# A change to a kernel

A Trainium2 kernel in Tile for eight cores. Each change is traced through the code before it is run; then its result is given, and at the end why.

## The inputs

From the reference program:

~~~python
D_MODEL = 1024
BATCH = 1
SEQ = 1024
DEPTH = 1
CHUNK = 64
Q_BLOCK = 128
SB_HEADS = 8
SB_HEAD_DIM = 64
SB_WIDTH = SB_HEADS * SB_HEAD_DIM
DA_HEADS = 4
DA_HEAD_DIM = 64
DA_V_DIM = 2 * DA_HEAD_DIM
DA_QK_WIDTH = DA_HEADS * 2 * DA_HEAD_DIM
DA_V_WIDTH = DA_HEADS * DA_V_DIM
D_FF = 2816
N_SUB = 3
EPS = 1e-6
NEG = -1e30
IN_SIZES = (SB_WIDTH, SB_WIDTH, SB_WIDTH, DA_QK_WIDTH, DA_QK_WIDTH, DA_V_WIDTH, D_MODEL, D_MODEL)
IN_WIDTH = sum(IN_SIZES)
IN_SPLITS = tuple(int(v) for v in np.cumsum(IN_SIZES)[:-1])
kernel_name = "hybrid_stickbreak_diffattn_macaron_block"
_drawn_inputs = setup_float32
def setup_float32(seed: int = 0) -> dict:
    key = jax.random.key(0)
    ks = jax.random.split(key, 24)
    f32 = jnp.float32
    def dense(k, shape, fan_in):
        return jax.random.normal(k, shape, f32) * fan_in ** -0.5
    L, D, F = DEPTH, D_MODEL, D_FF
    return {
        "x": jax.random.normal(ks[0], (BATCH, SEQ, D), f32),
        "c": jax.random.normal(ks[1], (BATCH, D), f32),
        "w_ada": dense(ks[2], (L, D, N_SUB * 3 * D), D),
        "b_ada": 0.01 * jax.random.normal(ks[3], (L, N_SUB * 3 * D), f32),
        "norm_pre": 1.0 + 0.05 * jax.random.normal(ks[4], (L, N_SUB, D), f32),
        "norm_post": 1.0 + 0.05 * jax.random.normal(ks[5], (L, N_SUB, D), f32),
        "ffn1_w_gate": dense(ks[6], (L, D, F), D),
        "ffn1_w_up": dense(ks[7], (L, D, F), D),
        "ffn1_w_down": dense(ks[8], (L, F, D), F),
        "w_in": dense(ks[9], (L, D, IN_WIDTH), D),
        "da_lambda_q1": 0.1 * jax.random.normal(ks[10], (L, DA_HEAD_DIM), f32),
        "da_lambda_k1": 0.1 * jax.random.normal(ks[11], (L, DA_HEAD_DIM), f32),
        "da_lambda_q2": 0.1 * jax.random.normal(ks[12], (L, DA_HEAD_DIM), f32),
        "da_lambda_k2": 0.1 * jax.random.normal(ks[13], (L, DA_HEAD_DIM), f32),
        "da_subln": 1.0 + 0.05 * jax.random.normal(ks[14], (L, DA_V_DIM), f32),
        "w_branch_sb": dense(ks[15], (L, SB_WIDTH, D), SB_WIDTH),
        "w_branch_da": dense(ks[16], (L, DA_V_WIDTH, D), DA_V_WIDTH),
        "w_out": dense(ks[17], (L, D, D), D),
        "ffn2_w_gate": dense(ks[18], (L, D, F), D),
        "ffn2_w_up": dense(ks[19], (L, D, F), D),
        "ffn2_w_down": dense(ks[20], (L, F, D), F),
    }
def setup_float32(seed=0):
    import zlib
    import numpy as np
    out = dict(_drawn_inputs(seed))
    spreads = {}
    factors = {'b_ada': 3.752,
     'da_lambda_q1': 198.08,
     'da_subln': 3.326,
     'da_lambda_q2': 40.2,
     'da_lambda_k2': 8.0}
    for name, (base, spread) in spreads.items():
        noise = np.random.default_rng([zlib.crc32(name.encode()), seed]).standard_normal(out[name].shape)
        drawn = base * np.exp(spread * noise) if base else spread * noise
        out[name] = __import__('jax').numpy.asarray(drawn.astype(out[name].dtype))
    for name, factor in factors.items():
        out[name] = (out[name] * factor).astype(out[name].dtype)
    return out
def setup_inputs():
    return {k: jnp.asarray(v).astype(jnp.bfloat16) for k, v in setup_float32(0).items()}
~~~

## The kernel

This version passes the check below.

~~~python
from contextlib import ExitStack
from concourse import mybir
import concourse.bass as bass
from concourse.masks import make_identity
bf = mybir.dt.bfloat16
f32 = mybir.dt.float32
i32 = mybir.dt.int32
A = mybir.AluOpType
AF = mybir.ActivationFunctionType
AX = mybir.AxisListType
EIGHT = ("core_a", "core_b", "hbm")
EPS = 1e-6
CH = [(0, 512), (512, 256), (768, 256)]
MT = [(0, 128), (128, 128), (256, 96)]
NC = len(CH)
TL = [t // 8 for _, t in CH]
TO = [t // 8 for t, _ in CH]
PARTS = [[(0, t)] for t in TL]
MM = 0.27
def input_shard_spec():
    return {
        "c": (None, EIGHT),
        "w_ada": (None, EIGHT, None),
        "ffn1_w_gate": (None, None, EIGHT),
        "ffn1_w_up": (None, None, EIGHT),
        "ffn1_w_down": (None, EIGHT, None),
        "ffn2_w_gate": (None, None, EIGHT),
        "ffn2_w_up": (None, None, EIGHT),
        "ffn2_w_down": (None, EIGHT, None),
    }
class Weaver:
    def __init__(self):
        self.now = 0.0
        self.tasks = []
        self.events = {}
    def spawn(self, prio, gen, at=0.0):
        self.tasks.append([at, prio, len(self.tasks), gen, None])
    def fire(self, name, delay=0.0):
        self.events[name] = self.now + delay
    def run(self):
        while self.tasks:
            for t in self.tasks:
                if t[4] is not None and t[4] in self.events:
                    t[0] = max(t[0], self.events[t[4]])
                    t[4] = None
            free = [t for t in self.tasks if t[4] is None]
            assert free, [t[4] for t in self.tasks]
            first = min(t[0] for t in free)
            self.now = max(self.now, first)
            t = min((t for t in free if t[0] <= self.now), key=lambda t: (t[1], t[2]))
            try:
                y = next(t[3])
            except StopIteration:
                self.tasks.remove(t)
                continue
            if isinstance(y, str):
                t[4] = y
            else:
                self.now += y[0]
                t[0] = self.now + y[1]
def kernel(tc, ins, outs):
    nc = tc.nc
    fin = [[nc.dram_tensor(f"fin{c}_{h}", [8 * tn, 1024], bf) for h, (_, tn) in enumerate(PARTS[c])] for c in range(NC)]
    wv_ = Weaver()
    fire = wv_.fire
    E = mybir.EngineType
    es = ExitStack()
    with es:
        es.enter_context(tc.manual_schedule(engines={E.PE, E.Activation, E.DVE, E.Pool, E.SP}))
        keep = es.enter_context(tc.sbuf_pool(name="keep", bufs=1))
        tmp = es.enter_context(tc.sbuf_pool(name="tmp", bufs=1))
        ps_mm = es.enter_context(tc.psum_pool(name="ps_mm", bufs=2))
        ps_sc = es.enter_context(tc.psum_pool(name="ps_sc", bufs=2))
        ps_ex = es.enter_context(tc.psum_pool(name="ps_ex", bufs=1))
        ps_sm = es.enter_context(tc.psum_pool(name="ps_sm", bufs=1))
        def sm_tile(shape, dt=f32):
            return ps_sm.tile(list(shape), dt, name="smt", tag="sm")
        def mm_tile(shape=(128, 512), dt=f32):
            return ps_mm.tile(list(shape), dt, name="mmt", tag="mm")
        def ex_tile(shape=(128, 512), dt=f32):
            return ps_ex.tile(list(shape), dt, name="ext", tag="ex")
        def sc_tile(shape=(128, 1024), dt=f32):
            return ps_sc.tile(list(shape), dt, name="sct", tag="sc")
        W = [keep.tile([128, 8, CH[c][1]], bf, name=f"W{c}") for c in range(NC)]
        Z = [keep.tile([128, 8, CH[c][1]], bf, name=f"Z{c}") for c in range(NC)]
        Y = [keep.tile([128, 8, 2 * TL[c]], bf, name=f"Y{c}") for c in range(NC)]
        YS = [keep.tile([128, 8, 2 * TL[c]], bf, name=f"YS{c}") for c in range(NC)]
        U1s = [keep.tile([128, 8, TL[c]], bf, name=f"U1s{c}") for c in range(NC)]
        U2s = [keep.tile([128, 8, TL[c]], bf, name=f"U2s{c}") for c in range(NC)]
        hT = [keep.tile([128, 8, TL[c]], f32, name=f"hT{c}") for c in range(NC)]
        md0s = keep.tile([128, 16], f32, name="md0s")
        md0 = keep.tile([128, 8, 16], f32, name="md0")
        md1s = keep.tile([128, 56], f32, name="md1s")
        md1 = keep.tile([128, 8, 56], f32, name="md1")
        cc = es.enter_context(
            tc.collective(
                replica_groups=[list(range(8))],
                shared_outs=[t[:] for t in (*W, *Z, *Y, md0, md1)] + [f[:, :] for g in fin for f in g],
                sems=2 + 4 * NC + 2 * sum(len(p) for p in PARTS),
            )
        )
        sems = list(cc.sems)
        def send(dst, src, **kw):
            s = sems.pop()
            inc = cc.remote_dma_broadcast_einops(dst, src, remote_sem=s, **kw)
            cc.wait_inc(s, inc, acquire=[dst])
        last = {}
        def mm(*a, **k):
            last["pe"] = nc.tensor.matmul(*a, **k)
            return last["pe"]
        def load(out, in_, gate=None):
            d = nc.sync.dma_start(out=out, in_=in_)
            if gate is not None:
                tc.add_manual_dep(
                    d.ins,
                    gate.ins.name,
                    mybir.DependencyInfo(mybir.DependencyClass.Sync, mybir.DependencyReason.DATA),
                    reason="bulk load behind the exchanges",
                )
        p1 = tc.sbuf_pool(name="p1", bufs=1)
        p1p = p1.__enter__()
        wada0 = p1p.tile([128, 2048], bf, name="wada0")
        wada1 = p1p.tile([128, 7168], bf, name="wada1")
        rows = p1p.tile([128, 128], bf, name="rows")
        half = keep.tile([128, 1], f32, name="half")
        nc.vector.memset(half[:], 0.5)
        nc.vector.memset(rows[96:128, :], 0.0)
        nc.sync.dma_start(out=rows[120:121, :], in_=ins["c"][0:1, :])
        nc.sync.dma_start(out=rows[0:72, :], in_=ins["b_ada"][0].rearrange("(a p) -> a p", p=128))
        nc.sync.dma_start(out=wada0[:], in_=ins["w_ada"][0, :, 0:2048])
        nc.sync.dma_start(out=rows[72:96, :], in_=ins["norm_pre"][0].rearrange("v (a p) -> (v a) p", p=128))
        nc.sync.dma_start(out=rows[96:120, :], in_=ins["norm_post"][0].rearrange("v (a p) -> (v a) p", p=128))
        xt = [p1p.tile([128, 2, 1024], bf, name=f"xt{i}") for i in range(4)]
        xs = [xt[i // 2][:, i % 2, :] for i in range(8)]
        def load_x(i):
            load(xt[i][:], ins["x"][0, 256 * i : 256 * i + 256, :].rearrange("(a p) f -> p a f", p=128))
        load_x(0)
        load_x(1)
        def ffn_tiles(n):
            wg = keep.tile([128, 8, 352], bf, name=f"wg{n}", tag="wg")
            wu = keep.tile([128, 8, 352], bf, name=f"wu{n}", tag="wu")
            wd = keep.tile([128, 3, 1024], bf, name=f"wd{n}", tag="wd")
            return wg, wu, wd
        def load_ffn(n, w, i, gate=None):
            if i < 2:
                v = ins[f"ffn{n}_w_{'gate' if i == 0 else 'up'}"][0].rearrange("(k p) f -> p k f", p=128)
                load(w[i][:], v, gate)
            else:
                d = ins[f"ffn{n}_w_down"][0]
                load(w[2][:, 0:2, :], d[0:256, :].rearrange("(k p) f -> p k f", p=128), gate)
                load(w[2][0:96, 2, :], d[256:352, :], gate)
        w1 = ffn_tiles(1)
        load_ffn(1, w1, 0)
        pid = nc.sync.partition_id()
        o64 = pid * 64
        o128 = (pid // 2) * 128
        warm = keep.tile([128, 1], f32, name="warm")
        nc.scalar.activation(warm[:], half[:], AF.Tanh)
        ident = keep.tile([128, 128], bf, name="ident")
        make_identity(nc, ident[:])
        def rsqrt(out, x, n):
            t = tmp.tile([128, n], f32, name="rs_t", tag="rs_s" if n <= 64 else "rs_l", bufs=2 if n <= 64 else 1)
            nc.vector.tensor_scalar(out.bitcast(i32), x.bitcast(i32), -0.5, 1597463007.0, A.mult, A.add)
            for _ in range(2):
                yield 0.0, 0.5
                nc.vector.tensor_tensor(t[:], out, out, A.mult)
                nc.vector.scalar_tensor_tensor(t[:], t[:], -0.5, x, A.mult, A.mult)
                nc.vector.scalar_tensor_tensor(out, t[:], 1.5, out, A.add, A.mult)
        prow = mm_tile((128, 128), bf)
        nc.tensor.transpose(prow[:], rows[:], ident[:])
        cols = keep.tile([128, 128], f32, name="cols")
        nc.vector.tensor_copy(cols[:], prow[:])
        cs = keep.tile([128, 1], f32, name="cs")
        csb = keep.tile([128, 1], bf, name="csb")
        nc.scalar.activation(cs[:], cols[:, 120:121], AF.Tanh, scale=0.5)
        nc.vector.scalar_tensor_tensor(cs[:], cs[:], 1.0, cols[:, 120:121], A.add, A.mult)
        nc.vector.tensor_scalar(csb[:], cs[:], 0.5, None, A.mult)
        pm = ex_tile((128, 16))
        for j in range(16):
            mm(pm[:, j : j + 1], wada0[:, 128 * j : 128 * j + 128], csb[:], start=True, stop=True)
        g0 = nc.vector.tensor_copy(md0s[:], pm[:])
        send(md0[:], md0s[:], repeat="R p v -> S p R v")
        load_ffn(1, w1, 1, g0)
        load_x(2)
        load_x(3)
        load_ffn(1, w1, 2)
        def warm_pe(n):
            p = sm_tile((128, 512))
            for _ in range(n):
                nc.tensor.matmul(p[:], ident[:], wada0[:, 0:512], start=True, stop=True)
        xsq = [p1p.tile([128, 1024], bf, name=f"xsq{j}") for j in range(2)]
        rsx = []
        pt_turn = [0]
        def pt_tile():
            pt_turn[0] += 1
            if pt_turn[0] % 2:
                return mm_tile((128, 512), bf)
            return sc_tile((128, 512), bf)
        def x_squares(h):
            tiles = [CH[h][0] // 128 + i for i in range(CH[h][1] // 128)]
            ms = keep.tile([128, 4], f32, name=f"ms{h}")
            rs = keep.tile([128, 4], f32, name=f"rs{h}")
            n = len(tiles)
            for i in range(n):
                x_ = xs[tiles[i]]
                if h or i % 2 == 0:
                    nc.scalar.activation(xsq[0][:], x_, AF.Square, scale=1.0 / 32, accum_out=ms[:, i : i + 1])
                else:
                    nc.vector.tensor_tensor_reduce(xsq[1][:], x_, x_, 1.0 / 1024, 0.0, A.mult, A.add, ms[:, i : i + 1])
            if h:
                yield 0.0, 2.5
            nc.vector.tensor_scalar(ms[:, 0:n], ms[:, 0:n], EPS, None, A.add)
            yield from rsqrt(rs[:, 0:n], ms[:, 0:n], n)
            yield 0.0, 0.5
            for i in range(n):
                x_ = xs[tiles[i]]
                if i == 2:
                    nc.scalar.activation(x_, x_, AF.Copy, scale=rs[:, i : i + 1])
                else:
                    nc.vector.tensor_scalar(x_, x_, rs[:, i : i + 1], None, A.mult)
        def x_transposes(h, f):
            t0, T = CH[h]
            pt = pt_tile()
            for i in range(T // 128):
                nc.tensor.transpose(
                    pt[:, 128 * i : 128 * i + 128], xs[t0 // 128 + i][:, 128 * f : 128 * f + 128], ident[:]
                )
            if f % 2:
                nc.scalar.activation(
                    W[h][:, f, :], pt[:, 0:T], AF.Identity, scale=a0[:, f : f + 1], bias=s0[:, f : f + 1]
                )
            else:
                nc.vector.tensor_scalar(W[h][:, f, :], pt[:, 0:T], a0[:, f : f + 1], s0[:, f : f + 1], A.mult, A.add)
        warm_pe(10)
        for _ in x_squares(0):
            pass
        red0 = keep.tile([128, 16], f32, name="red0")
        nc.vector.tensor_reduce(red0[:], md0[:].rearrange("p r v -> p v r"), AX.X, A.add)
        a0 = keep.tile([128, 8], f32, name="a0")
        s0 = keep.tile([128, 8], f32, name="s0")
        nc.vector.tensor_tensor(s0[:], red0[:, 0:8], cols[:, 0:8], A.add)
        nc.vector.tensor_tensor(a0[:], red0[:, 8:16], cols[:, 8:16], A.add)
        nc.vector.scalar_tensor_tensor(a0[:], a0[:], 1.0, cols[:, 72:80], A.add, A.mult)
        for f in range(8):
            x_transposes(0, f)
        onesD = keep.tile([128, 128], bf, name="onesD")
        onesV = keep.tile([128, 128], bf, name="onesV")
        negm = keep.tile([128, 128], bf, name="negm")
        tab = keep.tile([128, 8, 4], f32, name="tab")
        sel = keep.tile([128, 4], f32, name="sel")
        B = keep.tile([128, 1024], f32, name="B")
        lqk = keep.tile([128, 4, 64], bf, name="lqk")
        subln = keep.tile([128, 1], bf, name="subln")
        coef = keep.tile([128, 1], f32, name="coef")
        sub = keep.tile([128, 1], f32, name="sub")
        def prep():
            for c in range(1, NC):
                yield from x_squares(c)
                yield 0.0, 2.5
                for f in range(8):
                    x_transposes(c, f)
                    if f % 2:
                        yield 0.3, 1.2
                fire(f"W{c}")
        xo = p1p.tile([128, 1024], bf, name="xo")
        wq = keep.tile([128, 8, 128], bf, name="wq")
        wk = keep.tile([128, 8, 128], bf, name="wk")
        wv = keep.tile([128, 8, 192], bf, name="wv")
        wga = keep.tile([128, 8, 1024], bf, name="wga", tag="wga")
        wgd = keep.tile([128, 8, 1024], bf, name="wgd")
        win = ins["w_in"][0].rearrange("(k p) n -> p k n", p=128)
        D = {}
        def loads():
            yield 0.0, 1.0
            for c in range(NC):
                load(
                    xo[TO[c] : TO[c] + TL[c], :],
                    ins["x"][0, bass.ds(pid * TL[c] + CH[c][0], TL[c]), :],
                    last["pe"],
                )
            fire("xo", 4.0)
            for h in range(4):
                load(wada1[:, 1792 * h : 1792 * h + 1792], ins["w_ada"][0, :, 2048 + 1792 * h : 3840 + 1792 * h], last["pe"])
                yield 0.0, 1.6
            fire("wada1", 2.5)
            for dst, off in (
                (wk[:, :, 0:64], o64 + 512),
                (wk[:, :, 64:128], o64 + 2048),
                (wq[:, :, 0:64], o64),
                (wq[:, :, 64:128], o64 + 1536),
                (wv[:, :, 0:64], o64 + 1024),
            ):
                load(dst, win[:, :, bass.ds(off, 64)], last["pe"])
                yield 0.0, 1.8
            load(wv[:, :, 64:192], win[:, :, bass.ds(o128 + 2560, 128)], last["pe"])
            yield 0.0, 1.8
            for t, off in ((wga, 3072), (wgd, 4096)):
                for k in range(0, 8, 2):
                    load(t[:, k : k + 2, :], win[:, k : k + 2, off : off + 1024], last["pe"])
                    yield 0.0, 1.9
            yield "p2"
            for n, w in (("w_branch_sb", D["wsb"]), ("w_branch_da", D["wda"])):
                for k in range(0, 4, 2):
                    load(w[:, k : k + 2], ins[n][0].rearrange("(k p) f -> p k f", p=128)[:, k : k + 2], last["pe"])
                    yield 0.0, 1.9
            yield f"ffn1{NC - 1}"
            D["w2"] = ffn_tiles(2)
            for i in range(3):
                load_ffn(2, D["w2"], i, last["pe"])
                yield 0.0, 2.5
            fire("w2", 2.0)
            yield "gA1"
            D["wo"] = keep.tile([128, 8, 1024], bf, name="wo", tag="wga")
            for k in range(0, 8, 2):
                load(
                    D["wo"][:, k : k + 2],
                    ins["w_out"][0].rearrange("(k p) f -> p k f", p=128)[:, k : k + 2],
                    last["pe"],
                )
            fire("wo", 4.0)
        def consts():
            nc.vector.memset(onesD[:], 1.0 / 1024)
            nc.vector.memset(onesV[:], 1.0 / 128)
            for j, n in enumerate(("da_lambda_q1", "da_lambda_k1", "da_lambda_q2", "da_lambda_k2")):
                nc.gpsimd.dma_start(out=lqk[:, j, :], in_=ins[n][0:1, :].to_broadcast([128, 64]))
            nc.gpsimd.dma_start(out=subln[:], in_=ins["da_subln"][0].rearrange("(p o) -> p o", o=1))
            yield 0.0, 0.0
            nc.gpsimd.memset(negm[:], 0.0)
            nc.gpsimd.affine_select(
                out=negm[:], in_=negm[:], compare_op=A.is_gt, fill=-1e30, base=0, pattern=[[1, 128]], channel_multiplier=-1
            )
            for r in range(8):
                nc.gpsimd.memset(tab[:, r, 0:1], -8.0 * 2.0 ** (-2.0 * (r // 2 + 1)))
                nc.gpsimd.memset(tab[:, r, 1:2], float(r % 2))
                nc.gpsimd.memset(tab[:, r, 2:3], float(1 - r % 2))
            nc.gpsimd.memset(tab[:, :, 3:4], 0.0)
            nc.gpsimd.iota(B[:].bitcast(i32), pattern=[[1, 1024]], base=-896, channel_multiplier=-1)
            yield 0.0, 6.0
            vpid = nc.vector.partition_id()
            nc.vector.tensor_copy(sel[:], tab[:, bass.ds(vpid, 1), :].rearrange("p o f -> p (o f)"))
            nc.scalar.activation(B[:], B[:].bitcast(i32), AF.Abs)
            yield 0.0, 1.5
            nc.vector.tensor_scalar(B[:], B[:], sel[:, 0:1], None, A.mult)
            nc.vector.memset(B[0:64, 960:1024], -8e30)
            lt = keep.tile([128, 64], f32, name="lt")
            ls = keep.tile([128, 2], f32, name="ls")
            for j in range(2):
                nc.vector.tensor_tensor_reduce(
                    lt[:], lqk[:, 2 * j, :], lqk[:, 2 * j + 1, :], 1.0, 0.0, A.mult, A.add, ls[:, j : j + 1]
                )
            yield 0.0, 1.0
            le = keep.tile([128, 2], f32, name="le")
            nc.scalar.activation(le[:], ls[:], AF.Exp)
            lam = keep.tile([128, 1], f32, name="lam")
            nc.vector.tensor_tensor(lam[:], le[:, 0:1], le[:, 1:2], A.subtract)
            nc.vector.tensor_scalar(lam[:], lam[:], 0.2, sel[:, 1:2], A.add, A.mult)
            nc.vector.tensor_tensor(coef[:], sel[:, 2:3], lam[:], A.subtract)
            nc.vector.tensor_scalar(sub[:], subln[:], 0.8, None, A.mult)
            fire("consts", 0.5)
        def own():
            yield "xo"
            px = ex_tile((128, 8, 128), bf)
            for f in range(8):
                nc.tensor.transpose(px[:, f, :], xo[:, 128 * f : 128 * f + 128], ident[:])
            for c in range(NC):
                nc.vector.tensor_copy(hT[c][:], px[:, :, TO[c] : TO[c] + TL[c]])
            yield 0.7, 0.0
        G, av, sv = [], [a0], [s0[:]]
        def modul():
            yield "xo"
            yield "wada1"
            pm1 = ex_tile((128, 56))
            for j in range(56):
                mm(pm1[:, j : j + 1], wada1[:, 128 * j : 128 * j + 128], csb[:], start=True, stop=True)
            nc.vector.tensor_copy(md1s[:], pm1[:])
            send(md1[:], md1s[:], repeat="R p v -> S p R v")
            yield 3.0, 4.0
            mdb = keep.tile([128, 56], f32, name="mdb")
            nc.vector.tensor_reduce(mdb[:], md1[:].rearrange("p r v -> p v r"), AX.X, A.add)
            nc.vector.tensor_tensor(mdb[:], mdb[:], cols[:, 16:72], A.add)
            def vec(v):
                return mdb[:, 8 * (v - 2) : 8 * (v - 2) + 8]
            for i in range(3):
                g = keep.tile([128, 8], f32, name=f"G{i}")
                nc.vector.scalar_tensor_tensor(
                    g[:], vec(3 * i + 2), 0.5, cols[:, 96 + 8 * i : 104 + 8 * i], A.mult, A.mult
                )
                G.append(g)
            for i in (1, 2):
                a = keep.tile([128, 8], f32, name=f"a{i}")
                nc.vector.scalar_tensor_tensor(
                    a[:], vec(3 * i + 1), 1.0, cols[:, 72 + 8 * i : 80 + 8 * i], A.add, A.mult
                )
                av.append(a)
                sv.append(vec(3 * i))
            fire("mod", 2.0)
        def swap():
            yield f"W{NC - 1}"
            yield "mod"
            p1.__exit__(None, None, None)
            p2 = es.enter_context(tc.sbuf_pool(name="p2", bufs=1, reuse_waits="tile"))
            D["p2"] = p2
            D["wsb"] = p2.tile([128, 4, 1024], bf, name="wsb")
            D["wda"] = p2.tile([128, 4, 1024], bf, name="wda")
            D["QT"] = p2.tile([128, 1024], bf, name="QT")
            D["KT"] = p2.tile([128, 1024], bf, name="KT")
            D["V"] = p2.tile([128, 8, 256], bf, name="V")
            fire("p2")
        def bc8(v, n):
            return v.rearrange("p (f o) -> p f o", o=1).to_broadcast([128, 8, n])
        def bct(v, n, m=8):
            return v.rearrange("p (o t) -> p o t", o=1).to_broadcast([128, m, n])
        def ffn(n, c, rhs, need, dst):
            for e in need:
                yield e
            wg, wu, wd = w1 if n == 1 else D["w2"]
            T = CH[c][1]
            parts = PARTS[c] if n == 2 else [(0, TL[c])]
            cost = T / 512 * MM
            hs = []
            for m0, m in MT:
                pg = mm_tile()
                for k in range(8):
                    mm(pg[0:m, 0:T], wg[:, k, m0 : m0 + m], rhs(k), start=k == 0, stop=k == 7)
                    if k == 3 and T > 256:
                        yield 4 * cost, 0.0
                th = tmp.tile([128, T], f32, name="th", bufs=2)
                nc.scalar.activation(th[0:m], pg[0:m, 0:T], AF.Tanh, scale=0.5)
                nc.vector.scalar_tensor_tensor(th[0:m], th[0:m], 1.0, pg[0:m, 0:T], A.add, A.mult)
                yield (4 if T > 256 else 8) * cost, 0.0
                pu = sc_tile((128, 512)) if n == 1 or c else mm_tile()
                for k in range(8):
                    mm(pu[0:m, 0:T], wu[:, k, m0 : m0 + m], rhs(k), start=k == 0, stop=k == 7)
                    if k == 3 and T > 256:
                        yield 4 * cost, 0.0
                hh = tmp.tile([128, T], bf, name="hh", bufs=3)
                nc.vector.scalar_tensor_tensor(hh[0:m], th[0:m], 0.5, pu[0:m, 0:T], A.mult, A.mult)
                hs.append(hh)
                yield (4 if T > 256 else 8) * cost, 0.0
            tn = parts[0][1]
            nb = 512 // (8 * tn)
            S = keep.tile([128, len(parts), 8, 8, tn], bf, name="S", tag="S")
            for h, (lo, _) in enumerate(parts):
                for f0 in range(0, 8, nb):
                    odd = (f0 // nb) % 2
                    pd = (mm_tile if odd or (n == 2 and c == 0) else sc_tile)((128, nb, 8, tn))
                    for b in range(nb):
                        f = f0 + b
                        for k, (m0, m) in enumerate(MT):
                            mm(
                                pd[:, b],
                                wd[0:m, k, 128 * f : 128 * f + 128],
                                hs[k][0:m].rearrange("p (s t) -> p s t", s=8)[:, :, lo : lo + tn],
                                start=k == 0,
                                stop=k == 2,
                            )
                    o = S[:, h, :, f0 : f0 + nb, :]
                    src = pd[:].rearrange("p b s t -> p s b t")
                    if odd or n == 1:
                        nc.scalar.copy(o, src)
                    else:
                        nc.vector.tensor_copy(o, src)
                    yield 3 * MM * nb * tn / 64, 0.0
                d = dst[:] if len(parts) == 1 else dst[:, :, 8 * lo : 8 * lo + 8 * tn]
                send(d, S[:, h].rearrange("p s f t -> p s (f t)"), rearrange="R p S n -> S p R n")
                fire(f"F{n}{c}{h}", 1.2 + 2.9 * tn / 64)
            fire(f"ffn{n}{c}")
        def psum_sum(R, n):
            p = ex_tile()
            for r in range(8):
                mm(p[:, 0:n], ident[:], R[:, r], start=r == 0, stop=r == 7)
            return p
        def meansq_mm(sq, tl):
            pss = sm_tile((128, tl))
            for f in range(8):
                mm(pss[:], onesD[:], sq[:, f, :], start=f == 0, stop=f == 7)
            ms = tmp.tile([128, tl], f32, name="msq", tag="msq", bufs=2)
            nc.vector.tensor_scalar(ms[:], pss[:], EPS, None, A.add)
            rs = tmp.tile([128, tl], f32, name="rsq", tag="rsq", bufs=2)
            yield 0.2, 0.4
            yield from rsqrt(rs[:], ms[:], tl)
            yield 0.0, 0.5
            return rs
        def square(src, scale, tl):
            sq = tmp.tile([128, 8, tl], bf, name="sq", tag="sq", bufs=3)
            nc.scalar.activation(sq[:].rearrange("p f t -> p (f t)"), src, AF.Square, scale=scale)
            return sq
        def post(p, i, h, scale, tl, out, cost):
            n = 8 * tl
            yg = tmp.tile([128, 8, tl], f32, name="yg", tag="yg", bufs=2)
            sq = square(p[:, 0:n], scale, tl)
            nc.vector.tensor_tensor(
                yg[:], p[:, 0:n].rearrange("p (f t) -> p f t", f=8), bc8(G[i][:], tl), A.mult
            )
            yield cost, 1.0
            rs = yield from meansq_mm(sq, tl)
            nc.vector.tensor_tensor(yg[:], yg[:], bct(rs[:], tl), A.mult)
            nc.vector.tensor_tensor(out, h, yg[:], A.add)
            yield 0.0, 1.2
        def pre(i, c, dst):
            tl = TL[c]
            sq = square(hT[c][:].rearrange("p f t -> p (f t)"), 1.0, tl)
            ua = tmp.tile([128, 8, tl], f32, name="ua", tag="ua", bufs=2)
            nc.gpsimd.tensor_tensor(ua[:], hT[c][:], bc8(av[i][:], tl), A.mult)
            yield 0.0, 0.9
            rs = yield from meansq_mm(sq, tl)
            nc.vector.tensor_tensor(ua[:], ua[:], bct(rs[:], tl), A.mult)
            nc.vector.tensor_tensor(dst[:], ua[:], bc8(sv[i], tl), A.add)
            yield 0.0, 0.9
        def rhs0(c):
            return lambda k: W[c][:, k, :]
        def rhsg(t, c):
            v = t[:].rearrange("p r (f t) -> p r f t", f=8)
            return lambda k: v[:, :, k, :]
        def exchange1(c):
            yield f"F1{c}0"
            yield "mod"
            p = psum_sum(Z[c], 8 * TL[c])
            yield from post(p, 0, hT[c][:], 1.0, TL[c], hT[c][:], 8 * MM * TL[c] / 64)
            yield from pre(1, c, U1s[c])
            send(W[c][:], U1s[c][:].rearrange("p f t -> p (f t)"), repeat="R p n -> S p R n")
            fire(f"U1s{c}")
            fire(f"U1{c}", 1.2 + 2.9 * TL[c] / 64)
        TG = [[keep.tile([128, 8 * TL[c]], f32, name=f"tg{c}{b}") for b in range(2)] for c in range(NC)]
        def gates(c):
            yield f"U1s{c}"
            for br, w in enumerate((wga, wgd)):
                pg = mm_tile()
                tl = TL[c]
                for f in range(8):
                    for k in range(8):
                        mm(
                            pg[:, f * tl : (f + 1) * tl],
                            w[:, k, 128 * f : 128 * f + 128],
                            U1s[c][:, k, :],
                            start=k == 0,
                            stop=k == 7,
                        )
                nc.scalar.activation(TG[c][br][:], pg[:, 0 : 8 * tl], AF.Tanh, scale=0.5)
                if br == 0:
                    fire(f"gA{c}", 0.0)
                yield 2.4 * tl / 64, 0.0
            fire(f"g{c}")
        def attention(c):
            t0, T = CH[c]
            nr = 128 // TL[c]
            nq = T // 128
            yield f"U1{c}"
            yield "p2"
            yield "consts"
            if c:
                yield f"attn{c - 1}"
            p2, QT, KT, V = D["p2"], D["QT"], D["KT"], D["V"]
            u = rhsg(W[c], c)
            Wv = W[c][:].rearrange("p r (f t) -> p f r t", f=8)
            def u_copy(i):
                uc = p2.tile([128, 8, nr, TL[c]], bf, name="uc", tag="row", bufs=4)
                nc.vector.tensor_copy(uc[:], Wv[:, :, nr * i : nr * i + nr, :])
                return uc
            ucs = [u_copy(0)]
            for w, dst, eng in ((wk, KT, 0), (wq, QT, 1)):
                p = mm_tile()
                for k in range(8):
                    mm(p[:, 0:T], w[:, k, :], u(k), start=k == 0, stop=k == 7)
                if eng:
                    nc.scalar.copy(dst[:, t0 : t0 + T], p[:, 0:T])
                else:
                    nc.vector.tensor_copy(dst[:, t0 : t0 + T], p[:, 0:T])
                yield 8 * MM * T / 512, 0.0
            def v_proj(i):
                uc = ucs.pop()
                if i + 1 < nq:
                    ucs.append(u_copy(i + 1))
                p = mm_tile((128, 192))
                for k in range(8):
                    mm(p[:], uc[:, k].rearrange("p r t -> p (r t)"), wv[:, k, :], start=k == 0, stop=k == 7)
                kt = t0 // 128 + i
                nc.vector.tensor_scalar(V[:, kt, 0:64], p[:, 0:64], sel[:, 2:3], None, A.mult)
                nc.vector.tensor_scalar(V[:, kt, 64:128], p[:, 0:64], sel[:, 1:2], None, A.mult)
                nc.scalar.copy(V[:, kt, 128:256], p[:, 64:192])
            def scores(i):
                qt = t0 // 128 + i
                N = 128 * (qt + 1)
                qs = slice(128 * qt, 128 * qt + 128)
                pz = sc_tile()
                for n0 in range(0, N, 512):
                    n1 = min(N, n0 + 512)
                    end = n1 == N
                    mm(pz[:, n0:n1], QT[0:64, qs], KT[0:64, n0:n1], start=True, stop=not end, skip_group_check=True)
                    if end:
                        mm(pz[:, N - 128 : N], negm[:], ident[:], start=False, stop=True, skip_group_check=True)
                t = p2.tile([128, 1025], f32, name="t", bufs=2)
                nc.scalar.activation(t[:, 0:N], pz[:, 0:N], AF.Tanh, scale=0.0625)
                nc.gpsimd.tensor_scalar(t[:, 0:N], t[:, 0:N], -1.0, 1.0, A.mult, A.add)
                pd = sc_tile()
                for n0 in range(0, N, 512):
                    n1 = min(N, n0 + 512)
                    mm(pd[:, n0:n1], QT[64:128, qs], KT[64:128, n0:n1], start=True, stop=True)
                mx = tmp.tile([128, 1], f32, name="mx", bufs=3)
                nc.vector.tensor_tensor_reduce(
                    pd[:, 0:N], pd[:, 0:N], B[:, 1024 - N : 1024], 0.125, -3e38, A.add, A.max, mx[:]
                )
                nc.vector.tensor_scalar(mx[:], mx[:], -1.0, None, A.mult)
                pe = p2.tile([128, 1024], bf, name="pe", tag="row", bufs=4)
                sm = tmp.tile([128, 1], f32, name="sm", bufs=3)
                nc.scalar.activation(pe[:, 0:N], pd[:, 0:N], AF.Exp, bias=mx[:], accum_out=sm[:])
                nc.gpsimd.memset(t[:, N : N + 1], 1.0)
                rev = t[:, N - 1 :: -1]
                nc.vector.tensor_tensor_scan(rev, rev, half[:].to_broadcast([128, N]), 1.0, A.mult, A.mult)
                w = p2.tile([128, 1024], bf, name="w", tag="row", bufs=4)
                nc.gpsimd.tensor_tensor(w[:, 0:N], t[:, 1 : N + 1], t[:, 0:N], A.subtract)
                nc.vector.reciprocal(sm[:], sm[:])
                nc.vector.tensor_scalar(pe[:, 0:N], pe[:, 0:N], sm[:], coef[:], A.mult, A.mult)
                return w, pe
            def turn(i, src, a):
                nb = t0 // 128 + i + 1
                ptp = mm_tile((128, 8, 128), bf)
                for b in range(nb):
                    nc.tensor.transpose(ptp[:, b, :], src[:, 128 * b : 128 * b + 128], ident[:])
                wT = p2.tile([128, 8, 128], bf, name=f"wT{a}", bufs=1)
                nc.scalar.copy(wT[:, 0:nb, :], ptp[:, 0:nb, :])
                return wT
            def values(i, wTs):
                nb = t0 // 128 + i + 1
                po = sm_tile((128, 2, nr, TL[c]))
                for a, wT in wTs:
                    for b in range(nb):
                        mm(po[:, a], V[:, b, 128 * a : 128 * a + 128], wT[:, b, :], start=b == 0, stop=b == nb - 1)
                nc.vector.tensor_copy(
                    YS[c][:, nr * i : nr * i + nr, :].rearrange("p s (a t) -> p s a t", a=2),
                    po[:].rearrange("p a s t -> p s a t"),
                )
            def size(i):
                return (t0 // 128 + i + 1) / 8.0
            cur = scores(0)
            yield 1.2 * size(0), 0.0
            for i in range(nq):
                v_proj(i)
                yield 0.9, 0.0
            for i in range(nq):
                nxt = None
                if i + 1 < nq:
                    nxt = scores(i + 1)
                    yield 1.2 * size(i + 1), 2.0 * size(i) + 0.5
                else:
                    yield 0.0, 3.0
                wTs = []
                for a in (1, 0):
                    wTs.append((a, turn(i, cur[a], a)))
                    yield 0.65 * size(i) + 0.1, 0.0
                yield 0.0, 0.8
                values(i, wTs)
                yield 1.3 * size(i), 0.3
                cur = nxt
            send(Y[c][:], YS[c][:], rearrange="R p S n -> S p R n")
            fire(f"attn{c}")
            fire(f"Y{c}", 2.5)
        def mix(c):
            tl = TL[c]
            n = 8 * tl
            if c:
                yield f"mix{c - 1}"
            yield f"Y{c}"
            Yv = Y[c][:].rearrange("p (a b) n -> p a b n", b=2)
            ya = tmp.tile([128, 4, tl], bf, name="ya")
            yd = tmp.tile([128, 4, tl], f32, name="yd")
            nc.vector.tensor_tensor(yd[:], Yv[:, :, 0, tl:], Yv[:, :, 1, tl:], A.add)
            sq = tmp.tile([128, 4, tl], bf, name="sqd")
            nc.scalar.activation(sq[:], yd[:], AF.Square)
            nc.vector.tensor_tensor(ya[:], Yv[:, :, 0, 0:tl], Yv[:, :, 1, 0:tl], A.add)
            yield 0.0, 1.0
            pss = ex_tile()
            mm(pss[:, 0 : 4 * tl], onesV[:], sq[:].rearrange("p a t -> p (a t)"), start=True, stop=True)
            ms = tmp.tile([128, 4 * tl], f32, name="msd")
            nc.vector.tensor_scalar(ms[:], pss[:, 0 : 4 * tl], EPS, None, A.add)
            rs = tmp.tile([128, 4 * tl], f32, name="rsd")
            yield 0.1, 0.4
            yield from rsqrt(rs[:], ms[:], 4 * tl)
            yield 0.0, 0.5
            ydn = tmp.tile([128, 4, tl], bf, name="ydn")
            nc.vector.scalar_tensor_tensor(
                ydn[:], yd[:], sub[:], rs[:].rearrange("p (a t) -> p a t", a=4), A.mult, A.mult
            )
            yield f"g{c}"
            mg = tmp.tile([128, n], f32, name="mg")
            mgb = tmp.tile([128, 8, tl], bf, name="mgb")
            for br, (w, y) in enumerate(((D["wsb"], ya), (D["wda"], ydn))):
                tg = TG[c][br]
                pb = mm_tile()
                for f in range(8):
                    for k in range(4):
                        mm(
                            pb[:, f * tl : (f + 1) * tl],
                            w[:, k, 128 * f : 128 * f + 128],
                            y[:, k, :],
                            start=k == 0,
                            stop=k == 3,
                        )
                if br == 0:
                    nc.vector.scalar_tensor_tensor(mg[:], tg[:], 1.0, pb[:, 0:n], A.add, A.mult)
                    yield 1.2 * tl / 64, 1.0
                else:
                    nc.vector.scalar_tensor_tensor(tg[:], tg[:], 1.0, pb[:, 0:n], A.add, A.mult)
                    nc.vector.tensor_tensor(mgb[:].rearrange("p f t -> p (f t)"), mg[:], tg[:], A.add)
                    yield 1.2 * tl / 64, 1.5
            yield "wo"
            pz = ex_tile()
            for f in range(8):
                for k in range(8):
                    mm(
                        pz[:, f * tl : (f + 1) * tl],
                        D["wo"][:, k, 128 * f : 128 * f + 128],
                        mgb[:, k, :],
                        start=k == 0,
                        stop=k == 7,
                    )
            fire(f"mix{c}")
            yield from post(pz, 1, hT[c][:], 0.5, tl, hT[c][:], 2.4 * tl / 64)
            yield from pre(2, c, U2s[c])
            send(Z[c][:], U2s[c][:].rearrange("p f t -> p (f t)"), repeat="R p n -> S p R n")
            fire(f"U2{c}", 1.2 + 2.9 * TL[c] / 64)
        fins = [(c, h) for c in range(NC) for h in range(len(PARTS[c]))]
        def final(c, h):
            lo, tn = PARTS[c][h]
            n = 8 * tn
            yield f"F2{c}{h}"
            if c or h:
                yield f"fin{fins.index((c, h)) - 1}"
            src = W[c][:] if len(PARTS[c]) == 1 else W[c][:, :, 8 * lo : 8 * lo + n]
            p = psum_sum(src, n)
            hb = tmp.tile([128, 8, tn], bf, name="hb", tag="hb")
            yield from post(p, 2, hT[c][:, :, lo : lo + tn], 1.0, tn, hb[:], 8 * MM * tn / 64)
            pt = ex_tile((tn, 1024), bf)
            for f in range(8):
                nc.tensor.transpose(pt[:, 128 * f : 128 * f + 128], hb[:, f, :], ident[:])
            FS = tmp.tile([tn, 1024], bf, name="FS", tag="FS")
            nc.vector.tensor_copy(FS[:], pt[:])
            send(fin[c][h][:, :], FS[:], repeat="R t f -> S (R t) f")
            t0, T = CH[c]
            o = outs[0][0, t0 : t0 + T, :].rearrange("(r t) f -> r t f", r=8)[:, lo : lo + tn, :]
            nc.sync.dma_start(out=o, in_=fin[c][h][:, :].rearrange("(r t) f -> r t f", r=8))
            fire(f"fin{fins.index((c, h))}")
            yield 0.6, 0.0
        sp = wv_.spawn
        sp(0, loads())
        sp(1, prep(), 4.0)
        sp(1, consts(), 1.0)
        sp(1, own())
        sp(1, modul())
        sp(0, swap())
        sp(2, ffn(1, 0, rhs0(0), [], Z[0]))
        for c in range(1, NC):
            sp(2, ffn(1, c, rhs0(c), [f"W{c}", f"ffn1{c - 1}"], Z[c]))
        for c in range(NC):
            sp(1, exchange1(c))
            sp(3, attention(c))
            sp(4, gates(c))
            sp(4, mix(c))
        for c in range(NC):
            sp(6, ffn(2, c, rhsg(Z[c], c), [f"ffn2{c - 1}" if c else f"ffn1{NC - 1}", "w2", f"U2{c}"], W[c]))
        for c in range(NC):
            for h in range(len(PARTS[c])):
                sp(5, final(c, h))
        wv_.run()
~~~

## The check

Each version is built for the chip and then run in the instruction-level simulator with its race detector on. The run must end, and the outputs must be finite and agree with the reference within bounds. A version can fail by a data race, a semaphore race, a deadlock, NaN or inf, wrong values, a read of memory that it has not written, or a refusal by the build. The simulator fills memory that was never written with NaN and refuses most reads of bytes that still belong to an earlier tile. Tile gives a tile its slot at its first write; tiles of one tag take their slots in the order in which the code first writes them, while other ready work may be reordered; a deadlock over slots is found when the kernel is built. The race detector takes semaphore waits and drains, with what follows from them, as order. Queue order serves between TensorE's matmuls and transposes, except in the row-tile case below; on another engine it does not order a compute instruction's write after an earlier compute instruction's read, whatever the distance. It also counts as data races, when nothing orders them, two engines on one PSUM bank and 32-partition quadrant, reads included; two matmuls from different row tiles of one tiling mode into one bank and quadrant; and two Pool instructions in which different Q7 cores both read or both write the same 16 partitions, the cores being counted from each operand's start partition. A wait on an engine's compute instruction covers its earlier compute instructions. Most reads of SBUF or PSUM bytes last written under another tensor's name are refused, padding included.

## Change 1, to the kernel above

~~~diff
--- before.py
+++ after.py
@@ -10,7 +10,7 @@
 AX = mybir.AxisListType
 EIGHT = ("core_a", "core_b", "hbm")
 EPS = 1e-6
-CH = [(0, 512), (512, 256), (768, 256)]
+CH = [(0, 256), (256, 256), (512, 256), (768, 256)]
 MT = [(0, 128), (128, 128), (256, 96)]
 NC = len(CH)
 TL = [t // 8 for _, t in CH]
@@ -294,15 +294,18 @@
                 yield 0.0, 1.8
             load(wv[:, :, 64:192], win[:, :, bass.ds(o128 + 2560, 128)], last["pe"])
             yield 0.0, 1.8
+            fire("wqkv", 2.0)
             for t, off in ((wga, 3072), (wgd, 4096)):
                 for k in range(0, 8, 2):
                     load(t[:, k : k + 2, :], win[:, k : k + 2, off : off + 1024], last["pe"])
                     yield 0.0, 1.9
+            fire("wgates", 2.0)
             yield "p2"
             for n, w in (("w_branch_sb", D["wsb"]), ("w_branch_da", D["wda"])):
                 for k in range(0, 4, 2):
                     load(w[:, k : k + 2], ins[n][0].rearrange("(k p) f -> p k f", p=128)[:, k : k + 2], last["pe"])
                     yield 0.0, 1.9
+            fire("wbranch", 2.0)
             yield f"ffn1{NC - 1}"
             D["w2"] = ffn_tiles(2)
             for i in range(3):
@@ -524,6 +527,7 @@
         TG = [[keep.tile([128, 8 * TL[c]], f32, name=f"tg{c}{b}") for b in range(2)] for c in range(NC)]
         def gates(c):
             yield f"U1s{c}"
+            yield "wgates"
             for br, w in enumerate((wga, wgd)):
                 pg = mm_tile()
                 tl = TL[c]
@@ -546,6 +550,7 @@
             nr = 128 // TL[c]
             nq = T // 128
             yield f"U1{c}"
+            yield "wqkv"
             yield "p2"
             yield "consts"
             if c:
@@ -682,6 +687,7 @@
                 ydn[:], yd[:], sub[:], rs[:].rearrange("p (a t) -> p a t", a=4), A.mult, A.mult
             )
             yield f"g{c}"
+            yield "wbranch"
             mg = tmp.tile([128, n], f32, name="mg")
             mgb = tmp.tile([128, 8, tl], bf, name="mgb")
             for br, (w, y) in enumerate(((D["wsb"], ya), (D["wda"], ydn))):
~~~

### Trace

1. Hunks in order.
 - `CH` becomes four chunks of 256. `TL=[32]*4`, `TO=[0,32,64,96]`, `NC=4`. Touches every per-chunk tile, the `fin` tensors, the semaphores and the loops.
 - `fire("wqkv")`, `fire("wgates")` and `fire("wbranch")` are trace-time events in `loads`.
 - `gates`, `attention` and `mix` each yield on one of them. No instruction is added.

2. Semaphores. `sems=2+4*NC+2*sum(...)` gives 2+16+8=26. Sends: md0 and md1 (2), ffn1, exchange1, attention and mix (16), ffn2 and final (8). `pop()` is called 26 times, so each send has its own.

3. Shapes. First chunk: `x_squares(0)` uses tiles 0 and 1, both in `xt[0]`; columns 0:2 of `ms` and `rs` are written and read. Middle: chunk 2 uses tiles 4 and 5 in `xt[2]`. Last: 6 and 7 in `xt[3]`. Loads of `xo` fill partitions 0:32, 32:64, 64:96 and 96:128, so all 128 rows exist before the transposes. `hT[3]` takes `px[:, :, 96:128]`.

4. FFN. `tn=32`, `nb=512//256=2`, `f0=0,2,4,6`. `pd` is 2·8·32=512 fp32, exactly one bank. `n==2, c==0` takes `mm_tile`, with `pg` and `pu` in its two slots; `pg` is last read before `pu` is written. `S` is 4 KiB instead of 8. W, Z, Y and TG totals depend on the sum of `TL`, still 128, so space does not grow notably.

5. Attention. `nr=4`, `nq=2` everywhere. Chunk 0: `N=128,256`; KT columns 0:256 were just written. Chunk 3: `qt=6,7`, `N=896,1024`, with earlier columns written because of `attn{c-1}`. `row` order per chunk is uc0, w/pe of 0, uc1, w/pe of 1. Could the last pair need a slot read only later? Its holders are read by `v_proj` or `turn(0)` on TensorE, and those do not depend on the new `w`; no cycle.

6. Are weights read before they are loaded in trace order? `wk`, `wq` and `wv` are loaded before `wqkv`, `wga` and `wgd` before `wgates`, `wsb` and `wda` before `wbranch`. Each reader now yields on its event. `wo` has its own event.

7. Can the weaver's assert fire? `W3` comes from `prep`, `mod` needs `xo` and `wada1`, which precede the `p2` wait in `loads`. `ffn13` needs `W3`. `gA1` needs `wgates` and `U1s1`. No event waits on itself. Names such as `U1s0`, `U10`, `F100` and `ffn10` stay distinct.

8. `yield "gA1"` followed by `wo` in tag `wga`: gates(2) and gates(3) may still read `wga`. Does `wo` block a reader? The slot passes only after all readers of `wga`, so the cycle would be a `wo` matmul ahead of gates(3) on TensorE. Estimate: `prep` takes about 12.5 per chunk, so `W3` at 42, `ffn13` near 52, w2 loads until 59.5, `U1s3` near 64. Attention(0) can run freely only after 52, ends near 65, `Y0` about 67.5. Mix(0) then has idle yields of 1.0, 0.4, two of 0.5 and more before `wo`. Gates(3), ready at 64, takes TensorE in those idle spans and attention(1)'s gap near 70. The `wo` matmul falls around 75 or later. Gates(3) comes first, though by a few units of estimated time.

9. Does a blocked SP queue hold gates(3)? Its operand `U1s3` is local, and Z3's send was issued near 52, before `wo`. The engine used by later sends is not printed. Gates(3)'s first-branch matmuls need no later send.

10. Slots held across yields. `yg` has two buffers: exchange1(c) tasks are about ten apart and a post lasts about five; mixes are spaced by `mix{c}`, finals by `fin`. Three open posts do not arise in the estimate. `rs_l` now serves only n=128 of mix, serially.

11. Reused W and Z across cores. ffn2(c) writes W[c] after receiving every core's U2, which each sends after its attention(c) sent Y. Z[c] is overwritten by U2 after every Y, hence after every Z read in exchange1. The order chain holds per chunk.

12. `p1` exit: `swap` waits `W3` and `mod`. `own` precedes `modul` on the same `xo` event, so `xo` and `xs` readers are traced before the exit, and `reuse_waits="tile"` orders the reuse.

13. Forecast: the riskiest new access is gates(3) reading `wga` against `wo` in its slot, closed by mix(0)'s idle yields ahead of `yield "wo"`. That rests on estimated timing, so a deadlock is the remaining fear. A pass is expected.

Verdict before the run: it passes the check (chance of passing: 77 in 100).

### Result

The version passed the check.

## Why change 1 passed

A near version read memory that it had not written, or went out of bounds:

~~~text
concourse.bass_interp.WorkerFailure: Worker process crashed during simulation: 1 (exit code 1), 2 (exit code 1), 3 (exit code 1), 4 (exit code 1), 6 (exit code 1), 7 (exit code 1), 8 (exit code 1)
Worker 1 raised RuntimeError: Attempt to read data for sbuf tensor wgd_298 (id: 77) accessed memory that's uninitialized
(The other workers' errors are in this exception's `raised`, and on stderr.)
~~~

From that version to this one:

~~~diff
--- before.py
+++ after.py
@@ -295,8 +295,10 @@
             load(wv[:, :, 64:192], win[:, :, bass.ds(o128 + 2560, 128)], last["pe"])
             yield 0.0, 1.8
+            fire("wqkv", 2.0)
             for t, off in ((wga, 3072), (wgd, 4096)):
                 for k in range(0, 8, 2):
                     load(t[:, k : k + 2, :], win[:, k : k + 2, off : off + 1024], last["pe"])
                     yield 0.0, 1.9
+            fire("wgates", 2.0)
             yield "p2"
             for n, w in (("w_branch_sb", D["wsb"]), ("w_branch_da", D["wda"])):
@@ -304,4 +306,5 @@
                     load(w[:, k : k + 2], ins[n][0].rearrange("(k p) f -> p k f", p=128)[:, k : k + 2], last["pe"])
                     yield 0.0, 1.9
+            fire("wbranch", 2.0)
             yield f"ffn1{NC - 1}"
             D["w2"] = ffn_tiles(2)
@@ -525,4 +528,5 @@
         def gates(c):
             yield f"U1s{c}"
+            yield "wgates"
             for br, w in enumerate((wga, wgd)):
                 pg = mm_tile()
@@ -547,4 +551,5 @@
             nq = T // 128
             yield f"U1{c}"
+            yield "wqkv"
             yield "p2"
             yield "consts"
@@ -683,4 +688,5 @@
             )
             yield f"g{c}"
+            yield "wbranch"
             mg = tmp.tile([128, n], f32, name="mg")
             mgb = tmp.tile([128, 8, tl], bf, name="mgb")
~~~

The order in which the generators are traced decides the case. Tile derives a wait from earlier traced accesses, so a matmul traced before the load of its weight gets no dependency on that load.

The fragile place is `gates(0)`, which reads `wga`, then `wgd`. Adding up each generator's own printed costs, without the time that the other generators take in the loop (an estimate, not run), `loads` reaches the first `wgd` piece near 25.8 and the last near 31.5. With a first chunk of 256, `ffn(1, 0)` ends near 10 and "mod" fires near 19. `exchange1(0)` then needs about 9, so `U1s0` comes near 28: `wga` is complete, `wgd` is not.

The message fits: "sbuf tensor wgd_298 ... accessed memory that's uninitialized", and the one worker's message printed does not name `wga`. It names no reader, but only the second branch of `gates` reads `wgd`; `gates(0)` is the likely call.

`fire("wgates", 2.0)` after the last piece and `yield "wgates"` in `gates` put every load before every read in the trace. In the earlier passing kernel only timing did this: a 512-column first chunk put `U1s0` near 34 by the same estimate. The rule comes from the code and Tile's dependency tracking; the message confirms the unwritten read.

On a chip. No chip run of this version is shown, and a pass in the simulator leaves that open.

The trace in hindsight. Step 6 decided it: `wga` and `wgd` are loaded before `wgates`, and the reader yields on that event. It closed the risk without running the loop, so it did not show that `wgd`, not `wga`, is the tile read early once the first chunk shrinks to 256. Step 8 rested on estimated timing for `gates(3)` against `wo` in tag `wga`; the pass shows that the build found no slot deadlock there. Step 9 left the engine of later sends open, as it is not printed. Step 13 ranked the `wo` slot as riskiest, whereas the near version failed on the weight read that step 6 covers.

To carry over. When chunk sizes change in a kernel whose generators are ordered by estimated costs, check that each reader of a weight that another generator loads waits on an event fired after that weight's last load, since a read traced first gets no dependency on the load.
